# Pool-state staging and output rows moved through contiguous SBUF; gate one-hot construction widened to four tokens per instruction, built two steps ahead with PSUM scratch

A Trainium2 kernel in raw Bass, reviewed for correctness before it was run.

## The reference

~~~python
import jax, jax.numpy as jnp
from jax import lax
import numpy as np
D_MODEL = 2048
BATCH = 1
SEQ = 256
DEPTH = 1
DEC_BATCH = 8
DEC_SEQ = 4
PAST_LEN = 2048
PAGE_SIZE = 128
N_HEADS = 16
N_KV_HEADS = 4
HEAD_DIM = 64
Q_GROUP = N_HEADS // N_KV_HEADS
ATTN_WIDTH = N_HEADS * HEAD_DIM
KV_WIDTH = N_KV_HEADS * HEAD_DIM
WINDOW = 128
ATTN_BLOCK = 128
ROPE_THETA = 10000.0
POOL_WINDOWS = (2, 4, 8, 16)
N_POOL_GROUPS = 4
POOL_WIDTH = D_MODEL // 2
POOL_GROUP = POOL_WIDTH // N_POOL_GROUPS
POOL_OUT_GROUP = D_MODEL // N_POOL_GROUPS
POOL_HIST = max(POOL_WINDOWS) - 1
IN_WIDTH = ATTN_WIDTH + 2 * KV_WIDTH + POOL_WIDTH + 2 * D_MODEL
PEER_HEADS = 8
N_KEYS = 128
N_EXPERTS = N_KEYS * N_KEYS
D_KEY = 256
HALF_KEY = D_KEY // 2
PEER_TOPK = 16
PEER_CHUNK = 128
ALPHA = (2.0 * DEPTH) ** 0.25
BETA = (8.0 * DEPTH) ** -0.25
LN_EPS = 1e-5
NEG_INF = -1e30
kernel_name = 'hybrid_pool_swa_peer_decode_step'
def _layer_norm(x, g, b):
    xf = x.astype(jnp.float32)
    mu = jnp.mean(xf, axis=-1, keepdims=True)
    xc = xf - mu
    var = jnp.mean(xc * xc, axis=-1, keepdims=True)
    return (xc * lax.rsqrt(var + LN_EPS) * g.astype(jnp.float32) + b.astype(jnp.float32)).astype(x.dtype)
def _rope(x, pos):
    half = HEAD_DIM // 2
    inv = ROPE_THETA ** (-jnp.arange(half, dtype=jnp.float32) / half)
    ang = pos.astype(jnp.float32)[:, None] * inv[None, :]
    cos = jnp.cos(ang)[:, None, :]
    sin = jnp.sin(ang)[:, None, :]
    xf = x.astype(jnp.float32)
    x1, x2 = xf[..., :half], xf[..., half:]
    return jnp.concatenate([x1 * cos - x2 * sin, x2 * cos + x1 * sin], axis=-1).astype(x.dtype)
def _in_proj(x, w_in, b_in):
    B, T, _ = x.shape
    z = jnp.einsum('btd,de->bte', x, w_in) + b_in
    o1 = ATTN_WIDTH
    o2 = o1 + KV_WIDTH
    o3 = o2 + KV_WIDTH
    o4 = o3 + POOL_WIDTH
    o5 = o4 + D_MODEL
    q = z[..., :o1].reshape(B, T, N_HEADS, HEAD_DIM)
    k = z[..., o1:o2].reshape(B, T, N_KV_HEADS, HEAD_DIM)
    v = z[..., o2:o3].reshape(B, T, N_KV_HEADS, HEAD_DIM)
    u = z[..., o3:o4]
    g_pool = z[..., o4:o5]
    g_attn = z[..., o5:]
    return q, k, v, u, g_pool, g_attn
def _sink_attention(q, k, v, q_pos, k_pos, sinks):
    s = jnp.einsum('...qkgd,...skd->...kgqs', q, k).astype(jnp.float32) * (HEAD_DIM ** -0.5)
    dist = q_pos[..., :, None] - k_pos[..., None, :]
    valid = (k_pos[..., None, :] >= 0) & (dist >= 0) & (dist < WINDOW)
    s = jnp.where(valid[..., None, None, :, :], s, NEG_INF)
    sink = sinks.astype(jnp.float32).reshape(N_KV_HEADS, Q_GROUP)[:, :, None, None]
    m = jnp.maximum(jnp.max(s, axis=-1, keepdims=True), sink)
    p = jnp.exp(s - m)
    denom = jnp.sum(p, axis=-1, keepdims=True) + jnp.exp(sink - m)
    p = (p / denom).astype(v.dtype)
    return jnp.einsum('...kgqs,...skd->...qkgd', p, v)
def _attn_prompt(q, k, v, sinks):
    B, T = q.shape[:2]
    nb = T // ATTN_BLOCK
    pos = jnp.arange(T, dtype=jnp.int32)
    q = _rope(q, pos)
    k = _rope(k, pos)
    qb = q.reshape(B, nb, ATTN_BLOCK, N_KV_HEADS, Q_GROUP, HEAD_DIM)
    def band(a):
        prev = jnp.pad(a, ((0, 0), (ATTN_BLOCK, 0), (0, 0), (0, 0)))[:, :T]
        prev = prev.reshape(B, nb, ATTN_BLOCK, N_KV_HEADS, HEAD_DIM)
        cur = a.reshape(B, nb, ATTN_BLOCK, N_KV_HEADS, HEAD_DIM)
        return jnp.concatenate([prev, cur], axis=2)
    kb, vb = band(k), band(v)
    start = jnp.arange(nb, dtype=jnp.int32)[:, None] * ATTN_BLOCK
    q_pos = (start + jnp.arange(ATTN_BLOCK, dtype=jnp.int32)[None, :])[None]
    k_pos = (start - ATTN_BLOCK + jnp.arange(2 * ATTN_BLOCK, dtype=jnp.int32)[None, :])[None]
    o = _sink_attention(qb, kb, vb, q_pos, k_pos, sinks)
    return o.reshape(B, T, ATTN_WIDTH), k, v
def _attn_sample(q, k, v, cache_k, cache_v, sinks):
    DB, T = q.shape[:2]
    L = cache_k.shape[1]
    pos = PAST_LEN + jnp.arange(T, dtype=jnp.int32)
    q = _rope(q, pos)
    k = _rope(k, pos)
    k_all = jnp.concatenate([cache_k, k], axis=1)
    v_all = jnp.concatenate([cache_v, v], axis=1)
    k_pos = jnp.concatenate([PAST_LEN - L + jnp.arange(L, dtype=jnp.int32), pos])[None]
    q_pos = pos[None]
    qg = q.reshape(DB, T, N_KV_HEADS, Q_GROUP, HEAD_DIM)
    o = _sink_attention(qg, k_all, v_all, q_pos, k_pos, sinks)
    return o.reshape(DB, T, ATTN_WIDTH), k_all[:, -L:], v_all[:, -L:]
def _pool_mix(u_all, n_hist, first_pos, w_pool, pool_scale):
    B, L, _ = u_all.shape
    T = L - n_hist
    uf = u_all.astype(jnp.float32)
    cs = jnp.pad(jnp.cumsum(uf, axis=1), ((0, 0), (1, 0), (0, 0)))
    pos = first_pos + jnp.arange(T, dtype=jnp.int32)
    outs = []
    for g, w in enumerate(POOL_WINDOWS):
        lo, hi = g * POOL_GROUP, (g + 1) * POOL_GROUP
        ext = jnp.pad(cs[..., lo:hi], ((0, 0), (w - 1, 0), (0, 0)))
        wsum = ext[:, n_hist + w:L + w] - ext[:, n_hist:L]
        cnt = jnp.minimum(w, pos + 1).astype(jnp.float32)[None, :, None]
        outs.append(wsum / cnt - uf[:, n_hist:, lo:hi])
    d = jnp.stack(outs, axis=2).astype(u_all.dtype)
    y = jnp.einsum('btgc,gce->btge', d, w_pool) * pool_scale
    return y.reshape(B, T, D_MODEL)
def _merge(pool_br, attn_heads, g_pool, g_attn, w_attn_br, w_out):
    attn_br = jnp.einsum('bta,ad->btd', attn_heads, w_attn_br)
    m = jax.nn.sigmoid(g_pool) * pool_br + jax.nn.sigmoid(g_attn) * attn_br
    return jnp.einsum('btd,de->bte', m, w_out)
def _peer(h, w_query, sub_keys, peer_u, peer_v):
    shp = h.shape
    hf = h.reshape(-1, D_MODEL)
    n = hf.shape[0]
    n_chunks = -(-n // PEER_CHUNK)
    pad = n_chunks * PEER_CHUNK - n
    hp = jnp.pad(hf, ((0, pad), (0, 0))).reshape(n_chunks, PEER_CHUNK, D_MODEL)
    def chunk(xc):
        q = (xc @ w_query).reshape(PEER_CHUNK, PEER_HEADS, 2, HALF_KEY)
        s = jnp.einsum('chpe,hpne->chpn', q, sub_keys).astype(jnp.float32)
        ts, ti = lax.top_k(s, PEER_TOPK)
        cand = ts[:, :, 0, :, None] + ts[:, :, 1, None, :]
        cs, ci = lax.top_k(cand.reshape(PEER_CHUNK, PEER_HEADS, PEER_TOPK * PEER_TOPK), PEER_TOPK)
        i1 = jnp.take_along_axis(ti[:, :, 0], ci // PEER_TOPK, axis=-1)
        i2 = jnp.take_along_axis(ti[:, :, 1], ci % PEER_TOPK, axis=-1)
        idx = i1 * N_KEYS + i2
        gate = jax.nn.softmax(cs, axis=-1)
        a = jnp.einsum('cd,chkd->chk', xc, peer_u[idx])
        act = (jax.nn.gelu(a.astype(jnp.float32), approximate=False) * gate).astype(xc.dtype)
        return jnp.einsum('chk,chkd->cd', act, peer_v[idx])
    out = lax.map(chunk, hp).reshape(-1, D_MODEL)[:n]
    return out.reshape(shp)
def _post_norm_block(x, tok, ln1_g, ln1_b, w_query, sub_keys, peer_u, peer_v, ln2_g, ln2_b):
    h = _layer_norm(ALPHA * x + tok, ln1_g, ln1_b)
    return _layer_norm(ALPHA * h + _peer(h, w_query, sub_keys, peer_u, peer_v), ln2_g, ln2_b)
def setup_inputs(seed: int = 0) -> dict:
    key = jax.random.key(seed)
    ks = jax.random.split(key, 24)
    f32 = jnp.float32
    buf = min(WINDOW, PAST_LEN)
    nrm = lambda k, shape, scale: jax.random.normal(k, shape, f32) * scale
    return {
        'x_prompt': nrm(ks[0], (BATCH, SEQ, D_MODEL), 1.0),
        'x_sample': nrm(ks[1], (DEC_BATCH, DEC_SEQ, D_MODEL), 1.0),
        'cache_k': nrm(ks[2], (DEC_BATCH, buf, N_KV_HEADS, HEAD_DIM), 1.0),
        'cache_v': nrm(ks[3], (DEC_BATCH, buf, N_KV_HEADS, HEAD_DIM), 1.0),
        'state_pool': nrm(ks[4], (DEC_BATCH, POOL_HIST, POOL_WIDTH), 1.0),
        'w_in': nrm(ks[5], (D_MODEL, IN_WIDTH), D_MODEL ** -0.5),
        'b_in': nrm(ks[6], (IN_WIDTH,), 0.02),
        'attn_sinks': nrm(ks[7], (N_HEADS,), 0.5),
        'w_attn_br': nrm(ks[8], (ATTN_WIDTH, D_MODEL), ATTN_WIDTH ** -0.5),
        'w_pool': nrm(ks[9], (N_POOL_GROUPS, POOL_GROUP, POOL_OUT_GROUP), POOL_GROUP ** -0.5),
        'pool_scale': 1.0 + nrm(ks[10], (N_POOL_GROUPS, POOL_OUT_GROUP), 0.1),
        'w_out': nrm(ks[11], (D_MODEL, D_MODEL), BETA * D_MODEL ** -0.5),
        'ln1_g': 1.0 + nrm(ks[12], (D_MODEL,), 0.02),
        'ln1_b': nrm(ks[13], (D_MODEL,), 0.02),
        'w_query': nrm(ks[14], (D_MODEL, PEER_HEADS * D_KEY), D_MODEL ** -0.5),
        'sub_keys': nrm(ks[15], (PEER_HEADS, 2, N_KEYS, HALF_KEY), HALF_KEY ** -0.5),
        'peer_u': nrm(ks[16], (N_EXPERTS, D_MODEL), D_MODEL ** -0.5),
        'peer_v': nrm(ks[17], (N_EXPERTS, D_MODEL), BETA),
        'ln2_g': 1.0 + nrm(ks[18], (D_MODEL,), 0.02),
        'ln2_b': nrm(ks[19], (D_MODEL,), 0.02),
    }
def reference(x_prompt, x_sample, cache_k, cache_v, state_pool, w_in, b_in, attn_sinks, w_attn_br,
              w_pool, pool_scale, w_out, ln1_g, ln1_b, w_query, sub_keys, peer_u, peer_v, ln2_g, ln2_b):
    x = x_prompt
    for _ in range(DEPTH):
        q, k, v, u, g_pool, g_attn = _in_proj(x, w_in, b_in)
        attn_p, k_rot, v_p = _attn_prompt(q, k, v, attn_sinks)
        pool_p = _pool_mix(u, 0, 0, w_pool, pool_scale)
        tok = _merge(pool_p, attn_p, g_pool, g_attn, w_attn_br, w_out)
        x = _post_norm_block(x, tok, ln1_g, ln1_b, w_query, sub_keys, peer_u, peer_v, ln2_g, ln2_b)
        L_p = min(WINDOW, x.shape[1])
        k_win_prompt = k_rot[:, -L_p:]
        v_win_prompt = v_p[:, -L_p:]
        pool_hist_prompt = u[:, -POOL_HIST:]
    y_prompt = x
    x = x_sample
    for _ in range(DEPTH):
        q, k, v, u, g_pool, g_attn = _in_proj(x, w_in, b_in)
        attn_s, k_win_sample, v_win_sample = _attn_sample(q, k, v, cache_k, cache_v, attn_sinks)
        u_all = jnp.concatenate([state_pool, u], axis=1)
        pool_s = _pool_mix(u_all, state_pool.shape[1], PAST_LEN, w_pool, pool_scale)
        tok = _merge(pool_s, attn_s, g_pool, g_attn, w_attn_br, w_out)
        x = _post_norm_block(x, tok, ln1_g, ln1_b, w_query, sub_keys, peer_u, peer_v, ln2_g, ln2_b)
        pool_hist_sample = u_all[:, -POOL_HIST:]
    y_sample = x
    return (y_prompt, y_sample, k_win_prompt, v_win_prompt, pool_hist_prompt, k_win_sample, v_win_sample, pool_hist_sample)
_drawn_inputs = setup_inputs
def setup_inputs(seed=0):
    import zlib
    import numpy as np
    out = dict(_drawn_inputs(seed))
    spreads = {}
    factors = {'b_in': 2.763, 'attn_sinks': 8.0, 'ln2_g': 2.841, 'ln2_b': 2.912}
    for name, (base, spread) in spreads.items():
        noise = np.random.default_rng([zlib.crc32(name.encode()), seed]).standard_normal(out[name].shape)
        drawn = base * np.exp(spread * noise) if base else spread * noise
        out[name] = __import__('jax').numpy.asarray(drawn.astype(out[name].dtype))
    for name, factor in factors.items():
        out[name] = (out[name] * factor).astype(out[name].dtype)
    return out
~~~

## The kernel before

This version passed the check below.

Parts that the change does not touch are left out, as marked.

~~~python
from contextlib import ExitStack
import numpy as np
import concourse.bass as bass
from concourse import mybir
F32 = mybir.dt.float32
F32R = mybir.dt.float32r
U32 = mybir.dt.uint32
ALU = mybir.AluOpType
ACT = mybir.ActivationFunctionType
AX_X = mybir.AxisListType.X
P = 128
D = 2048
SEQ = 256
DB, DS = 8, 4
NS = DB * DS
T = SEQ + NS
PAST = 2048
HEADS, KVH, HD = 16, 4, 64
QG = HEADS // KVH
AW, KW = HEADS * HD, KVH * HD
WIN = 128
PW = D // 2
HIST = 15
PG = 4
PH, NK, HK, TOPK = 8, 128, 128, 16
ALPHA = 2.0 ** 0.25
EPS = 1e-5
NEG = -1e30
SCALE = HD ** -0.5
KT = D // P
HU = KT * P // 2
CH = 3
NHALF = 2 * PH
PHASES = {"u": (8, 1), "kv": (4, 1), "q": (8, 1), "gates": (32, 1), "pool": (2, 8), "attn": (8, 2),
# ... lines 35 to 41 left out
UNITS = _u
ACT_EV0 = {"u": 0, "kv": 8, "q": 12, "gates": 20, "query": 52, "peer_u": 68}
DVE_EV0 = {"pool": 0, "attn": 16, "out": 32, "peer_v": 48}
SAMPLE_UNITS = 8
HEAD_UNITS = (32 - SAMPLE_UNITS) // QG
POOL_PAIRS = (range(1, 4), range(1, 8))
AFFINE = (0, 12)
BLOCKS = 16
BEFORE, WITH = 5, 9
TOKS = T // (WITH * 8)
TG = TOKS * 8
CONST = {}
# ... lines 54 to 58 left out
CONSTS = _c
VEC = {}
# ... lines 61 to 65 left out
VECS = _c
def const_table():
# ... lines 68 to 73 left out
    pos = np.concatenate([np.arange(SEQ), PAST + np.tile(np.arange(DS), DB)]).astype(np.float32)
    ang = (pos[None, :] * inv.astype(np.float32)[:, None]).astype(np.float32)
    put("cos", np.tile(np.cos(ang), (4, 1)))
    put("sin", np.tile(np.sin(ang), (4, 1)))
# ... lines 78 to 89 left out
class Tally:
    def __init__(self, sem):
        self.sem, self.base, self.k = sem, 0, 0
    def inc(self, instruction):
        instruction.then_inc(self.sem, 1)
        self.k += 1
# ... lines 96 to 102 left out
def layer(nc, xT, w_in, w_pool, w_attn, w_out, w_query, keysT, peer_u, peer_v, vecs, consts,
# ... lines 104 to 106 left out
    with ctx:
        def sb(name, shape, dt=F32):
            return ctx.enter_context(nc.sbuf_tensor(name, shape, dt))
        def sem(name):
            return ctx.enter_context(nc.semaphore(name))
        a_dram = nc.dram_tensor("gelu_scratch", (2 * BLOCKS, P, 4 * T), F32, kind="Internal").ap()
        g_dram = nc.dram_tensor("gate_scratch", (BLOCKS, P, WITH, 8 * TG), F32, kind="Internal").ap()
# ... lines 114 to 116 left out
        R = sb("R", [P, KT, T])
# ... lines 118 to 123 left out
        with (nc.sbuf_tensor("g_stage", [P, 2, P, TG], F32) as gs,
              nc.sbuf_tensor("gate_T", [P, T], F32) as gT,
              nc.sbuf_tensor("gate_hi", [P, T], F32R) as gh,
              nc.sbuf_tensor("gate_lo", [P, T], F32R) as gl):
# ... lines 128 to 131 left out
        with (nc.sbuf_tensor("arena_head", [P, head], F32),
              nc.sbuf_tensor("onehots", [P, 2, 3, TOKS, P], F32R) as OH):
            pass
        F = sb("F", [P, (212863 - 4 * (6 * KT * P + 5 * KT * T + VECS + CONSTS + P)) // 4 - 64])
        def carve(off, *shape):
            n = int(np.prod(shape))
            assert off + n <= F.shape[1], (off, shape, F.shape)
            ap = F[:, off:off + n]
            names = "abcd"[:len(shape)]
            if len(shape) > 1:
                ap = ap.rearrange(f"p ({' '.join(names)}) -> p {' '.join(names)}",
                                  **dict(zip(names, shape)))
            return ap, off + n
        GG, o_front = carve(0, 32, T)
        UP, o = carve(o_front, 8, 16 + SEQ)
        US, o = carve(o, 8, DB, 20)
        PT = []
        for _ in range(2):
            t1, o = carve(o, 2, 16 + SEQ)
            t2, o = carve(o, 2, DB, 20)
            PT.append((t1, t2))
        PD, o = carve(o, 2, T)
        QK = R[:, 0:8, :]
        K2 = R[:, 8:10, :]
        V2 = R[:, 10:12, :]
        KK = R[:, 10:12, :]
        RT = [R[:, 12:16, :], None]
        QD = R[:, 12:16, :].rearrange("p a t -> p (a t)")[:, 0:2 * DB * 64].rearrange(
            "p (h b n) -> p h b n", h=2, b=DB)
        RT[1], _ = carve(o_front + 8 * (16 + SEQ) + 8 * DB * 20, 4, T)
        KC, o = carve(o_front, 2, DB, P)
        VC, o = carve(o, DB, KW)
        CS, o2 = carve(o_front + 2 * DB * P + DB * KW, 4, P)
        SM, o2 = carve(o2, 4, 2 * WIN)
        VN, o2 = carve(o2, 2, KW)
        VS, o2 = carve(o2, KW)
        SX, o2 = carve(o2, 4, 8)
        QW, o2 = carve(o2, 2, QG, NS)
        PS, o = carve(o_front, 2, 4, P)
        QS, o = carve(o, 2, T)
        SP_, o = carve(o, 4, 2 * WIN)
        SUMS = GG[:, 22:26, :].rearrange("p (k j) t -> p k j t", k=2)
        SQ = GG[:, 26:28, :]
        VAR, RSTD, TMP, MEAN = (GG[:, 28 + n, :] for n in range(4))
# ... lines 176 to 199 left out
        ps = ctx.enter_context(nc.psum_tensor("ps", [P, 8, 512], F32))
        SB4 = ps[:, 2:6, :]
        TB = ps[:, 6, :]
        OB = ps[:, 7, :]
        LNP = (OB[:, 0:T], ps[:, 2, 0:T])
        HO = (OB[:, 0:256], OB[:, 256:512])
# ... lines 206 to 229 left out
        h_pt, h_ptc, h_pv, h_oh, h_ol = (sem(n) for n in (
            "h_probs_turned", "h_probs_copied", "h_pv", "h_o_hi", "h_o_lo"))
        m_split = sem("merged_split")
        ln_pe, ln_dve, n_aff, n_hi, n_lo = (sem(n) for n in (
            "ln_pe", "ln_dve", "ln_scaled", "h_hi", "h_lo"))
        n_full, y_affine = sem("h_ready"), sem("y_affine_by_dve")
        ln_mean, ln_pcentred = sem("ln_mean"), sem("ln_centred_by_pool")
        ln_centred, ln_var, ln_sqrt, y_normed = (sem(n) for n in (
            "ln_centred", "ln_variance", "ln_sqrt", "y_normed"))
        sc_ev = sem("key_scores_copied")
        r_pe, r_exp_in, r_exp, r_idx = (sem(n) for n in (
            "route_pe", "route_shifted", "route_exp", "route_choices"))
        oh_ready, g_ev, g_stored = sem("onehots_ready"), sem("gates_evicted"), sem("gates_stored")
        a_stored = [sem("gelu_stored_0"), sem("gelu_stored_1")]
        blk_in = [sem("block_in_0"), sem("block_in_1")]
        act_ready, y_init = sem("gated_ready"), sem("y_init")
        stored, u_stored, kv_stored = sem("outputs_stored"), sem("u_stored"), sem("kv_stored")
        ones_set = sem("ones_set")
        block = ctx.enter_context(nc.Block())
        def bc(ap, axis, n):
            a = ap.unsqueeze(axis)
            shape = list(a.shape)
            shape[axis] = n
            return a.broadcast_to(shape)
        def block_piece(sp, b, s, n, i=None):
            if n < 2:
                dst, src = AB[:, s, 4 * n:4 * n + 4, :].rearrange("p e t -> p (e t)"), \
                    a_dram[bass.ds(2 * b + n, 1)].rearrange("a p n -> p (a n)")
            else:
                w = slice(0, 5) if n == 2 else slice(5, WITH)
                dst, src = GB[:, s, w, :], g_dram[bass.ds(b, 1), :, w, :].rearrange("a p w n -> p (a w) n")
            if n == 0 and i is not None:
                sp.wait_ge(act_ready, 8 * (2 * i + s + 1))
                for m in range(2):
                    sp.wait_ge(a_stored[m], 16 * (2 * i + s + 3) + 1)
            sp.dma_start(dst, src).then_inc(blk_in[s], 16)
        def gate_bank(j, t):
            return ps[:, 2 + 2 * (j % 2) + t // 2, 256 * (t % 2):256 * (t % 2) + 256].rearrange(
                "p (s e) -> p s e", s=2)
        def own_rows(t, odd):
            return t[64 * odd:64 * odd + 64, 8:16, SEQ:T].rearrange("p (a n) t -> p a n t", a=2)
        def own_cols(odd):
            return OB[64 * odd:64 * odd + 64, :].rearrange("p (a g n t) -> p a g n t", a=2, g=2, n=QG)[:, :, odd]
        def o_tiles(t, m, c):
            return t[:, 8:16, c * P:c * P + P].rearrange("p (a b) t -> p a b t", a=2)[
                :, :, bass.ds(m, 1), :].rearrange("p a b t -> p a (b t)")
        def norm_first(ve, own, link, n, done, take):
            def pair(i):
                return R[:, 2 * i:2 * i + 2, :] if isinstance(i, int) else R[:, bass.ds(2 * i, 2), :]
# ... lines 279 to 320 left out
            ve.wait_ge(ln_dve, 4 * n + 3)
            ve.tensor_tensor(SQ[:, 1], R[:, 15, :], R[:, 15, :], ALU.mult).then_inc(ln_dve, 1)
        def norm_last(ve, link, n):
            by_pool = [2 * p + j for p in POOL_PAIRS[n] for j in range(2)]
# ... lines 325 to 351 left out
            for e in range(KT):
# ... lines 353 to 356 left out
                else:
                    ve.wait_ge(ln_centred, affs[1] + own_tiles.index(e) + 1)
                ve.tensor_tensor(R[:, e, :], R[:, e, :], RSTD, ALU.mult).then_inc(n_aff, 1)
                if e - 2 >= AFFINE[n]:
                    affine(e - 2)
            for e in range(KT - 2, KT):
                affine(e)
        def norm_pool(pool, n):
            pool.wait_ge(ln_mean, n + 1)
            for p in POOL_PAIRS[n]:
                r = R[:, 2 * p:2 * p + 2, :]
                pool.tensor_tensor(r, r, bc(MEAN, 1, 2), ALU.subtract).then_inc(ln_pcentred, 1)
        def norm_act(act, n):
            act.wait_ge(ln_var, n + 1)
# ... lines 371 to 381 left out
        def values(pe, c, probs):
            for g in range(KVH):
                r = slice(64 * (g % 2), 64 * (g % 2) + 64)
                out = HO[c][r, P * (g // 2):P * (g // 2) + P]
                for kb, pr in enumerate(probs):
                    last = pe.matmul(out, VN[:, kb, g * HD:g * HD + HD], pr[:, g, :],
                                     start=(kb == 0), stop=(kb == len(probs) - 1))
            return last
        @block.sync
        def _(sp):
            def load(src, u0, i, j):
                for h in range(2):
                    sp.wait_ge(lo_ready, 2 * (u0 + j) + h - 3 + i * 4)
                    sp.dma_start(raw[:, j % 2, h * HU:h * HU + HU], src[:, h * HU:h * HU + HU])\
                        .then_inc(loaded[2 * (j % 2) + h], 16)
            def stream(src, u0, n, first=0):
                with sp.Fori(0, n // 2) as i:
                    for j in range(2):
                        load(src[first + 2 * i + j], u0, i, j)
            for n in range(4):
                sp.dma_start(R[:, 4 * n:4 * n + 4, :], xT[:, 4 * n:4 * n + 4, :]).then_inc(x_loaded[n], 16)
                if n in (0, 1):
                    for j in range(2):
                        sp.dma_start(raw[:, j, n * HU:n * HU + HU], w_in[j, :, n * HU:n * HU + HU])\
                            .then_inc(loaded[2 * j + n], 16)
            sp.dma_start(vec[:, :], vecs).then_inc(vec_in, 16)
            sp.wait_ge(lo_ready, 3)
            stream(w_in, 2, 2, first=2)
            sp.dma_start(cst[:, :], consts).then_inc(consts_in, 16)
            sp.dma_start(UP[:, :, 0:16], stT[:, 0:8, 0:16]).then_inc(state_in, 16)
            sp.dma_start(US[:, :, :, 0:16], stT[:, :, 16:16 + DB * 16].rearrange("p a (b s) -> p a b s", b=DB))\
                .then_inc(state_in, 16)
            stream(w_in, 4, 20, first=4)
            sp.wait_ge(d_split, PG)
            sp.wait_ge(u_stored, 32)
            sp.wait_ge(q_rope, 1)
            sp.dma_start(KC, kcT).then_inc(caches_in, 16)
            sp.dma_start(VC, vc).then_inc(caches_in, 16)
            stream(w_in, 24, 28, first=24)
            for n in range(2):
                load(w_pool[n], UNIT0["pool"], 0, n)
            stream(w_attn, UNIT0["attn"], 8)
            sp.wait_ge(h_pv, 2 * QG)
            sp.wait_ge(kv_stored, 32)
            sp.dma_start(R[:, :, :], xT).then_inc(x_again, 16)
            stream(w_out, UNIT0["out"], 8)
            sp.wait_ge(m_split, KT)
            sp.dma_start(SK, keysT).then_inc(keys_in, 16)
            stream(w_out, UNIT0["out"] + 8, 8, first=8)
            stream(w_query, UNIT0["query"], 16)
            stream(peer_u, UNIT0["peer_u"], (BLOCKS - 1) * 8)
            sp.wait_ge(g_stored, 64 * WITH + 65)
            for n in range(2):
                sp.wait_ge(a_stored[n], 33)
# ... lines 436 to 480 left out
        def _(act):
            def hi(phase, i, j):
# ... lines 483 to 485 left out
                for h in range(2):
                    act.wait_ge(loaded[2 * k + h], 16 * (UNIT0[phase] // 2 + (j + 1) // 2 + 1) + i * 8)
                    s = slice(h * HU, h * HU + HU)
                    act.activation(wh[:, k, s], raw[:, k, s], ACT.Copy).then_inc(hi_ready, 1)
            def wait_out(phase, n):
                act.wait_ge(outs_done, OUT0[phase] + n + 2)
# ... lines 492 to 499 left out
            for n in range(4):
                act.wait_ge(x_loaded[n], 16)
                act.activation(ah[:, 4 * n:4 * n + 4, :], R[:, 4 * n:4 * n + 4, :], ACT.Copy).then_inc(x_hi, 1)
                if n in (0, 1):
                    for j in range(2):
                        act.wait_ge(loaded[2 * j + n], 16)
                        s = slice(n * HU, n * HU + HU)
                        act.activation(wh[:, j, s], raw[:, j, s], ACT.Copy).then_inc(hi_ready, 1)
            act.wait_ge(vec_in, 16)
            def ev_u(i, j):
                wait_out("u", i + j)
                bias = V("b_in")[:, bass.ds(i + j, 1)]
                act.activation(UP[:, bass.ds(i + j, 1), 16:16 + SEQ], ps[:, j:j + 1, 0:SEQ], ACT.Identity, bias=bias)
                act.activation(US[:, bass.ds(i + j, 1), :, 16:20].rearrange("p a b s -> p (a b) s"),
                               ps[:, j, SEQ:T].rearrange("p (b s) -> p b s", b=DB),
                               ACT.Identity, bias=bias).then_inc(ev_act, 1)
            hi("u", 0, 1)
            for j in range(2):
                ev_u(0, j)
            units("u", 6, 2, ev_u)
            act.wait_ge(ev_act, 8)
            act.dma_start(uT, UP[:, :, 16 + SEQ - HIST:]).then_inc(u_stored, 16)
            act.dma_start(us, US[:, :, :, 16:20]).then_inc(u_stored, 16)
            act.wait_ge(x_lo, 4)
            def ev_kv(i, j):
                wait_out("kv", i + j)
                act.activation(R[:, bass.ds(8 + i + j, 1), :], ps[:, j:j + 1, 0:T], ACT.Identity,
                               bias=V("b_in")[:, bass.ds(8 + i + j, 1)]).then_inc(ev_act, 1)
            def ev_q(i, j):
                wait_out("q", i + j)
                act.activation(R[:, bass.ds(i + j, 1), :], ps[:, j:j + 1, 0:T], ACT.Identity,
                               bias=V("b_in")[:, bass.ds(12 + i + j, 1)]).then_inc(ev_act, 1)
            def ev_gate(i, j):
                wait_out("gates", i + j)
                act.activation(GG[:, bass.ds(i + j, 1), :], ps[:, j % 2:j % 2 + 1, 0:T], ACT.Sigmoid,
                               bias=V("b_in")[:, bass.ds(20 + i + j, 1)]).then_inc(ev_act, 1)
            units("kv", 4, 0, ev_kv)
            units("q", 8, 0, ev_q)
            act.wait_ge(k_rope, 1)
            act.dma_start(kT, K2).then_inc(kv_stored, 16)
            act.dma_start(vT, V2).then_inc(kv_stored, 16)
            for j in range(SAMPLE_UNITS):
                if j == 0:
                    act.wait_ge(v_turned, 1)
                    act.wait_ge(d_split, PG)
                    act.activation(VN, TB.rearrange("p (a b) -> p a b", a=2), ACT.Copy).then_inc(v_copied, 1)
                    act.activation(VS[0:NS, :], OB[0:NS, 0:KW], ACT.Copy).then_inc(v_copied, 1)
                if j == 3:
                    act.wait_ge(sc_cache, 1)
                    act.activation(CS, ps[:, 2, :].rearrange("p (a b) -> p a b", a=4), ACT.Copy)\
                        .then_inc(sc_copied, 1)
                if j == 5:
                    act.wait_ge(s_sm, 2)
                    act.activation(SM[:, :, 0:WIN + NS], SM[:, :, 0:WIN + NS], ACT.Exp).then_inc(s_exp, 1)
                    act.activation(SX[:, 1, 0:4], SX[:, 1, 0:4], ACT.Exp).then_inc(s_exp, 1)
                if j == 6:
                    act.wait_ge(s_pt, 1)
                    act.activation(CS, TB.rearrange("p (a b) -> p a b", a=4), ACT.Copy).then_inc(s_ptc, 1)
                    act.activation(SM[0:NS, 0:2, :].rearrange("p a b -> p (a b)"),
                                   ps[0:NS, 2, :], ACT.Copy).then_inc(s_ptc, 1)
                hi("gates", 0, j)
                if j == 7:
                    act.wait_ge(s_pv, 1)
                    for odd in range(2):
                        act.activation(own_rows(bh, odd), own_cols(odd), ACT.Copy).then_inc(s_oh, 1)
                ev_gate(0, j)
            def attn_out(m, c):
# ... lines 567 to 569 left out
            with act.Fori(0, QG) as m:
                first = SAMPLE_UNITS + HEAD_UNITS * m
                for j in range(HEAD_UNITS):
# ... lines 573 to 579 left out
                    if j in (3, 4, 5):
                        n = j - 3
                        act.wait_ge(h_pt, 3 * m + n + 1)
                        dst = (CS, PS[:, 0], PS[:, 1])[n]
                        act.activation(dst, TB.rearrange("p (a b) -> p a b", a=4), ACT.Copy).then_inc(h_ptc, 1)
                    hi("gates", first, j)
                    if j == 5:
# ... lines 587 to 602 left out
            def ev_query(i, j):
                wait_out("query", i + j)
                act.activation(QT[:, j, :], ps[:, j, 0:T], ACT.Copy).then_inc(ev_act, 1)
            ev_query(0, 0)
            hi("query", 0, 1)
            ev_query(0, 1)
            units("query", 14, 2, ev_query)
            def ev_peer(i, j):
                wait_out("peer_u", 8 * i + j)
                if j % 4 == 0:
                    act.wait_ge(a_stored[j // 4], 16 * i + 1)
                act.activation(ST[:, j // 4, j % 4, :], ps[:, j % 2, 0:T], ACT.Gelu).then_inc(ev_act, 1)
            def store_half(i, half):
                act.wait_ge(ev_act, ACT_EV0["peer_u"] + 8 * i + 4 * half + 4)
                act.dma_start(a_dram[2 * i + half], ST[:, half, :, :].rearrange("p e t -> p (e t)"))\
                    .then_inc(a_stored[half], 16)
            def store_gates(w, n):
                if n == 0:
                    act.wait_ge(g_ev, 8 * w + 9)
                    act.wait_ge(g_stored, 64 * w + 65)
                act.dma_start(g_dram[4 * n:4 * n + 4, :, bass.ds(w, 1), :].rearrange("b p w n -> p b (w n)"),
                              gs[:, bass.ds(w % 2, 1), 32 * n:32 * n + 32, :].rearrange(
                                  "p a (b e) t -> p b (a e t)", b=4)).then_inc(g_stored, 16)
            def peer_block(i, w=None):
                for j in range(8):
                    hi("peer_u", 8 * i, j)
# ... lines 629 to 633 left out
                store_half(i, 1)
            act.wait_ge(sc_ev, NHALF + 2)
            with act.Fori(0, BEFORE - 1) as i:
                peer_block(i)
# ... lines 638 to 651 left out
            for e in range(AFFINE[1]):
                act.wait_ge(n_aff, KT + e + 1)
                act.activation(R[:, e, :], R[:, e, :], ACT.Identity, scale=V("g2")[:, e:e + 1],
                               bias=V("b2")[:, e:e + 1]).then_inc(y_normed, 1)
        @block.vector
        def _(ve):
            own = Tally(dve)
            def link(instruction):
                ve.wait_ge(dve, own.inc(instruction))
            for s in (h_prob, h_ol, g_ev):
                ve.sem_inc(s, 1)
            ve.memset(tiny[:, :], 0.0)
            ve.memset(ones[:, :], 1.0 / D).then_inc(ones_set, 1)
            ve.wait_ge(ones_set, 1)
            for n in range(4):
                ve.wait_ge(x_hi, n + 1)
                s = slice(4 * n, 4 * n + 4)
                ve.tensor_tensor(al[:, s, :], R[:, s, :], ah[:, s, :].bitcast(F32), ALU.subtract).then_inc(x_lo, 1)
            ve.wait_ge(ev_act, 8)
            ve.wait_ge(consts_in, 16)
            ve.wait_ge(state_in, 32)
            ratio = C("ratio").rearrange("p (g s) -> p g s", g=PG)
            for g in range(PG):
                t = slice(2 * g, 2 * g + 2)
                src = (UP[:, t], US[:, t])
                for level in range(g + 1):
                    step = 1 << level
                    lo = 2 * step
                    dst = PT[level % 2]
                    ve.tensor_tensor(dst[0][:, :, lo:], src[0][:, :, lo:], src[0][:, :, lo - step:-step], ALU.add)
                    link(ve.tensor_tensor(dst[1][:, :, :, lo:], src[1][:, :, :, lo:],
                                          src[1][:, :, :, lo - step:-step], ALU.add))
                    src = dst
                link(ve.tensor_tensor(src[0][:, :, 16:32], src[0][:, :, 16:32], bc(ratio[:, g, :], 1, 2), ALU.mult))
                w = 1.0 / (2 << g)
                ve.scalar_tensor_tensor(out=PD[:, :, 0:SEQ], in0=src[0][:, :, 16:], scalar=w,
                                        in1=UP[:, t, 16:], op0=ALU.mult, op1=ALU.subtract)
                for k in range(2):
                    last = ve.scalar_tensor_tensor(
                        out=PD[:, k, SEQ:T].rearrange("p (b s) -> p b s", b=DB), in0=src[1][:, k, :, 16:],
                        scalar=w, in1=US[:, 2 * g + k, :, 16:], op0=ALU.mult, op1=ALU.subtract)
                link(last)
                link(ve.tensor_copy(bh[:, t, :], PD))
# ... lines 695 to 753 left out
            for odd in range(2):
                ve.tensor_tensor(own_rows(bl, odd), own_cols(odd), own_rows(bh, odd).bitcast(F32), ALU.subtract)\
                    .then_inc(s_ol, 1)
            join_halves(QS, lambda r, half: R[r, half:half + 1, :]).then_inc(h_q, 1)
            with ve.Fori(0, QG) as m:
                own.start(m, 2 * 6)
                sink = V("sink")[:, bass.ds(4 * m, 4)]
                for c, n in ((0, WIN), (1, 2 * WIN)):
# ... lines 762 to 767 left out
                    softmax(buf, n, sink, x, h_sm)
                join_halves(QS, lambda r, half: R[r, bass.ds(2 * m + 2 + half, 1), :]).then_inc(h_q, 1)
                for c, n in ((0, WIN), (1, 2 * WIN)):
                    divide(SM if c == 0 else SP_, n, slice(4 * c, 4 * c + 4), h_exp, 4 * m + 2 * c + 2, h_prob)
# ... lines 772 to 776 left out
            for o in range(16):
                ve.wait_ge(outs_done, OUT0["pool"] + o + 2)
                ve.scalar_tensor_tensor(out=GG[:, o, :], in0=ps[:, o % 2, 0:T], scalar=V("scale")[:, o:o + 1],
                                        in1=GG[:, o, :], op0=ALU.mult, op1=ALU.mult).then_inc(ev_dve, 1)
            ve.wait_ge(ev_dve, 16)
            with ve.Fori(0, 8) as i:
                own.start(i, 2 * 2)
                for j in range(2):
                    o = 2 * i + j
                    ve.wait_ge(outs_done, OUT0["attn"] + o + 2)
                    ve.tensor_tensor(GG[:, bass.ds(16 + o, 1), :], ps[:, j:j + 1, 0:T],
                                     GG[:, bass.ds(16 + o, 1), :], ALU.mult).then_inc(ev_dve, 1)
                    ve.wait_ge(ev_dve, DVE_EV0["attn"] + o + 1)
                    link(ve.tensor_tensor(GG[:, bass.ds(o, 1), :], GG[:, bass.ds(16 + o, 1), :],
# ... lines 791 to 796 left out
            def take_out(i, j):
# ... lines 798 to 800 left out
                ve.scalar_tensor_tensor(out=r, in0=r, scalar=ALPHA, in1=ps[:, j:j + 1, 0:T],
                                        op0=ALU.mult, op1=ALU.add).then_inc(ev_dve, 1)
            ve.wait_ge(m_split, KT)
            norm_first(ve, own, link, 0, DVE_EV0["out"], take_out)
            norm_last(ve, link, 0)
            ve.wait_ge(n_lo, KT // 2)
            ve.tensor_scalar(R[:, :, :], R[:, :, :], ALPHA, None, ALU.mult).then_inc(y_init, 1)
            ve.sem_inc(sc_ev, 1)
            ve.memset(SC[:, 2], 0.0).then_inc(sc_ev, 1)
            ve.wait_ge(sc_ev, 2)
            with ve.Fori(0, NHALF // 2) as i:
                for j in range(2):
                    ve.wait_ge(r_pe, 2 * i + j + 1)
                    ve.tensor_copy(SC[:, 0:2, bass.ds(2 * i + j, 1), :].rearrange("p c a n -> p c (a n)"),
                                   ps[:, 2 + j, 0:256].rearrange("p (c n) -> p c n", c=2))
                    ve.tensor_copy(SC[0:NS, 2, bass.ds(2 * i + j, 1), :], ps[0:NS, 2 + j, 256:384].unsqueeze(1))\
                        .then_inc(sc_ev, 1)
            ve.wait_ge(sc_ev, NHALF + 2)
            def hold(mark):
                ve.wait_ge(dve, mark)
                ve.tensor_copy(tiny[:, 1:2], tiny[:, 0:1])
            def top16(scores, best, index):
# ... lines 823 to 829 left out
                hold(stage(lambda c: ve.max(best[c][:, 8:16], scores[c])))
                ve.wait_ge(dve, stage(lambda c: ve.max_index(index[c][:, 8:16], best[c][:, 8:16], scores[c])))
            with ve.Fori(0, NHALF) as i:
                own.start(i, 1 + 15)
# ... lines 834 to 842 left out
            with ve.Fori(0, PH) as h:
# ... lines 844 to 853 left out
                ve.tensor_copy(CI[:, :, bass.ds(h, 1), :].rearrange("p c a n -> p c (a n)").bitcast(U32),
                               LI.bitcast(U32)).then_inc(r_idx, 1)
                ve.wait_ge(r_idx, NHALF + h + 1)
                own.stop(PH)
            link(ve.tensor_copy(CS1, CV[:, :, :, 0:1]))
# ... lines 859 to 865 left out
            link(ve.tensor_copy(X2, I2.bitcast(U32)))
            iota16 = C("iota")[:, 0:16]
            for c in range(CH):
                for half, (x, out) in enumerate(((X1, I1), (X2, I2))):
                    e4 = E4.rearrange("p (h k) j -> p h k j", h=PH)
                    ks = bc(bc(iota16, 1, PH), 2, TOPK)
                    link(ve.tensor_tensor(e4, bc(x[:, c], 3, 16), ks, ALU.is_equal))
                    names = TI[:, c].rearrange("p (h s) j -> p s h j", s=2)[:, half]
                    link(ve.tensor_tensor(e4, e4, bc(names, 2, TOPK), ALU.mult))
                    link(ve.tensor_reduce(out[:, c].rearrange("p h k -> p (h k)"), E4, AX_X, ALU.add))
            ve.wait_ge(r_exp, 1)
            link(ve.tensor_reduce(flat(CS1).rearrange("p a b -> p (a b)"), flat(CV), AX_X, ALU.add))
            link(ve.reciprocal(CS1, CS1))
            ve.tensor_tensor(flat(GA), flat(CV), flat(CS1).broadcast_to([P, CH * PH, TOPK]), ALU.mult)\
                .then_inc(r_idx, 1)
            for n, dst in enumerate((I1T, I2T, gT[:, :])):
                ve.wait_ge(r_pe, NHALF + n + 1)
                link(ve.tensor_copy(dst, ps[:, 4 + n, 0:T]))
            link(ve.tensor_copy(gh[:, :], gT[:, :]))
            link(ve.tensor_tensor(gl[:, :], gT[:, :], gh[:, :].bitcast(F32), ALU.subtract))
            iota = C("iota")
            with ve.Fori(0, WITH) as i:
                own.start(i, 8)
                for j in range(8):
                    n = 8 * i + j
                    ve.wait_ge(r_pe, NHALF + 3 + n - 1)
                    for t in range(TOKS):
                        tok = bass.ds(TG * i + TOKS * j + t, 1)
                        ve.tensor_scalar(OH[:, j % 2, 0, t, :], iota, I2T[:, tok], None, ALU.is_equal)
                        for half, g in enumerate((gh, gl)):
                            last = ve.tensor_scalar(OH[:, j % 2, 1 + half, t, :], iota, I1T[:, tok],
                                                    g[:, tok].bitcast(F32), ALU.is_equal, ALU.mult)
                    last.then_inc(oh_ready, 1)
                    ve.wait_ge(r_pe, NHALF + 3 + n + 1)
                    if j == 0:
                        ve.wait_ge(g_stored, 64 * i + 1)
                    both = ps[:, 2 + 2 * (j % 2):4 + 2 * (j % 2), :].rearrange("p b (t s e) -> p (b t) s e", t=2, s=2)
                    link(ve.tensor_copy(GS, both[:, :, 1, :]))
                    ve.tensor_tensor(gs[:, bass.ds(i % 2, 1), :, TOKS * j:TOKS * j + TOKS].rearrange(
                                         "p a e t -> p t (a e)"), both[:, :, 0, :], GS, ALU.add).then_inc(g_ev, 1)
                own.stop(WITH)
            def gate(s, e):
                a = AB[:, s, e, :].rearrange("p (w t) -> p w t", w=WITH)
                g = GB[:, s].rearrange("p w (e t) -> p w e t", e=8)[:, :, e, :]
                link(ve.tensor_tensor(a, a, g, ALU.mult))
                link(ve.tensor_copy(ah[:, 8 * s + e, :], AB[:, s, e, :]))
                ve.tensor_tensor(al[:, 8 * s + e, :], AB[:, s, e, :], ah[:, 8 * s + e, :].bitcast(F32),
                                 ALU.subtract).then_inc(act_ready, 1)
            def take(o, j, i):
                ve.wait_ge(outs_done, OUT0["peer_v"] + i + o + 2)
                ve.tensor_tensor(R[:, j, :], R[:, j, :], ps[:, o % 2, 0:T], ALU.add).then_inc(ev_dve, 1)
            ve.wait_ge(g_ev, 8 * WITH + 1)
            ve.wait_ge(blk_in[0], 64)
            for e in range(8):
                gate(0, e)
            ve.wait_ge(y_init, 1)
            def v_block(i, s):
                ve.wait_ge(blk_in[1 - s], 64 * (i + s + 1))
                ve.wait_ge(outs_done, OUT0["peer_v"] + 32 * i + 16 * s + 1)
# ... lines 925 to 934 left out
            def take_last(i, j):
                o = 2 * i + j
                r = R[:, bass.ds(o, 1), :] if not isinstance(i, int) else R[:, o:o + 1, :]
                ve.wait_ge(outs_done, OUT0["peer_v"] + 16 * (BLOCKS - 1) + o + 2)
                ve.tensor_tensor(r, r, ps[:, j:j + 1, 0:T], ALU.add).then_inc(ev_dve, 1)
            ve.wait_ge(act_ready, 8 * BLOCKS)
            norm_first(ve, own, link, 1, DVE_EV0["peer_v"] + 16 * (BLOCKS - 1), take_last)
            norm_last(ve, link, 1)
        @block.tensor
        def _(pe):
            def product(bank, slot, tiles, mh, ml, u, m_wait=None):
                out = ps[:, bank, 0:T]
                for n, (t, k) in enumerate(tiles):
# ... lines 948 to 962 left out
            FULL = [(k, k) for k in range(KT)]
            def unit(phase, evicted, ev0, i, j, mh, ml, m_wait=None):
                pe.wait_ge(evicted, ev0 + i + j - 1)
                product(j % 2, j % 2, FULL, mh, ml, UNIT0[phase] + i + j, m_wait)
# ... lines 967 to 973 left out
            def together(u0, mh, ml, come, groups):
                passes = ((wh, mh), (wh, ml), (wl, mh))
                def step(j, k, n):
# ... lines 977 to 979 left out
                    if n != 1 and k % 8 == 0:
                        mark = 2 * (k // 8) + j if u0 == 0 else 2 * (u0 + j) + k // 8
                        pe.wait_ge(hi_ready if n == 0 else lo_ready, mark + 1)
                    last = pe.matmul(ps[:, j, 0:T], w[:, j, k * P:k * P + P], m[:, k, :],
                                     start=(k == 0 and n == 0), stop=(k == KT - 1 and n == 2))
# ... lines 985 to 1101 left out
            with pe.Fori(0, 4) as i:
                for j in range(2):
                    pairs("attn", 2 * i, j, lambda k: bh[:, 8 + k, :], lambda k: bl[:, 8 + k, :])
            def out_unit(i, j, m_wait=None):
                unit("out", ev_dve, DVE_EV0["out"], i, j, a_op(ah), a_op(al), m_wait=m_wait)
            out_unit(0, 0, m_wait=(m_split, 1))
# ... lines 1108 to 1117 left out
            def key_scores(l, j):
# ... lines 1119 to 1121 left out
                for c, n in ((0, P), (1, P), (2, NS)):
                    last = pe.matmul(ps[0:n, 2 + j:3 + j, c * P:c * P + P], QT[:, j, c * P:c * P + n], rhs,
                                     start=True, stop=True)
                last.then_inc(r_pe, 1)
            for j in range(2):
                pe.wait_ge(ev_act, ACT_EV0["query"] + j - 1)
# ... lines 1128 to 1145 left out
            for j in range(8):
                if j == 7:
                    pe.wait_ge(r_idx, NHALF + PH + 1)
                    for src, dst in ((I1, ps[:, 4, :]), (I2, ps[:, 5, :]), (GA, ps[:, 6, :])):
                        for c, n in ((0, P), (1, P), (2, NS)):
                            last = pe.transpose(dst[:, c * P:c * P + n],
                                                src[0:n, c].rearrange("p h k -> p (h k)"), ident[0:n, 0:n])
                        last.then_inc(r_pe, 1)
                u_unit(8 * (BEFORE - 1), j)
            with pe.Fori(0, WITH) as i:
                for j in range(8):
                    n = 8 * i + j
                    pe.wait_ge(oh_ready, n + 1)
                    if j >= 2:
                        pe.wait_ge(g_ev, n)
                    else:
                        pe.wait_ge(g_ev, 8 * i + 1)
                    for t in range(TOKS):
                        last = pe.matmul(gate_bank(j, t), OH[:, j % 2, 0, t, :], OH[:, j % 2, 1:3, t, :],
                                         start=True, stop=True)
                    last.then_inc(r_pe, 1)
                    u_unit(8 * (BEFORE + i), j)
            with pe.Fori(BEFORE + WITH, BLOCKS) as i:
# ... lines 1169 to 1192 left out
def kernel(x_prompt, x_sample, cache_k, cache_v, state_pool, w_in, b_in, attn_sinks, w_attn_br,
# ... lines 1194 to 1238 left out
    args = [nc.dram_tensor(f"in_{k}", a.shape, F32, kind="ExternalInput").ap() for k, a in ins.items()]
    args += [nc.dram_tensor(f"out_{k}", s, F32, kind="ExternalOutput").ap() for k, s in outs.items()]
# ... lines 1241 to 1255 left out
~~~

## The change

The change removes short-run DMAs from the pooling phase. The state arrives as one contiguous load into idle gate rows and VectorE scatters it, while ScalarE gathers the pool-history and sample-`u` rows into contiguous buffers before they are stored. In routing, twelve small per-token `tensor_scalar` instructions per step become four wide `tensor_tensor` instructions over broadcast operands, with the iota and the first-name mask held in PSUM banks 7 and 6. One-hots for step n+2 are built during step n, so TensorE always has the next batch ready.

~~~diff
--- before.py
+++ after.py
@@ -150,8 +150,11 @@
             t1, o = carve(o, 2, 16 + SEQ)
             t2, o = carve(o, 2, DB, 20)
             PT.append((t1, t2))
         PD, o = carve(o, 2, T)
+        SIN = GG[:, 20:24, :].rearrange("p a t -> p (a t)").rearrange("p (a n) -> p a n", a=8)
+        UOUT = GG[:, 30, 0:8 * NS]
+        HOUT = GG[:, 31, 0:8 * HIST]
         QK = R[:, 0:8, :]
         K2 = R[:, 8:10, :]
         V2 = R[:, 10:12, :]
         KK = R[:, 10:12, :]
@@ -244,8 +247,9 @@
         blk_in = [sem("block_in_0"), sem("block_in_1")]
         act_ready, y_init = sem("gated_ready"), sem("y_init")
         stored, u_stored, kv_stored = sem("outputs_stored"), sem("u_stored"), sem("kv_stored")
         ones_set = sem("ones_set")
+        u_rows, state_set = sem("u_rows_gathered"), sem("pool_state_set")
         block = ctx.enter_context(nc.Block())
         def bc(ap, axis, n):
             a = ap.unsqueeze(axis)
             shape = list(a.shape)
@@ -407,11 +411,9 @@
             sp.dma_start(vec[:, :], vecs).then_inc(vec_in, 16)
             sp.wait_ge(lo_ready, 3)
             stream(w_in, 2, 2, first=2)
             sp.dma_start(cst[:, :], consts).then_inc(consts_in, 16)
-            sp.dma_start(UP[:, :, 0:16], stT[:, 0:8, 0:16]).then_inc(state_in, 16)
-            sp.dma_start(US[:, :, :, 0:16], stT[:, :, 16:16 + DB * 16].rearrange("p a (b s) -> p a b s", b=DB))\
-                .then_inc(state_in, 16)
+            sp.dma_start(SIN, stT).then_inc(state_in, 16)
             stream(w_in, 4, 20, first=4)
             sp.wait_ge(d_split, PG)
             sp.wait_ge(u_stored, 32)
             sp.wait_ge(q_rope, 1)
@@ -517,10 +519,12 @@
             for j in range(2):
                 ev_u(0, j)
             units("u", 6, 2, ev_u)
             act.wait_ge(ev_act, 8)
-            act.dma_start(uT, UP[:, :, 16 + SEQ - HIST:]).then_inc(u_stored, 16)
-            act.dma_start(us, US[:, :, :, 16:20]).then_inc(u_stored, 16)
+            act.activation(HOUT.rearrange("p (a s) -> p a s", a=8), UP[:, :, 16 + SEQ - HIST:], ACT.Copy)\
+                .then_inc(u_rows, 1)
+            act.activation(UOUT.rearrange("p (a s) -> p a s", a=8 * DB),
+                           US[:, :, :, 16:20].rearrange("p a b s -> p (a b) s"), ACT.Copy).then_inc(u_rows, 1)
             act.wait_ge(x_lo, 4)
             def ev_kv(i, j):
                 wait_out("kv", i + j)
                 act.activation(R[:, bass.ds(8 + i + j, 1), :], ps[:, j:j + 1, 0:T], ACT.Identity,
@@ -532,11 +536,15 @@
             def ev_gate(i, j):
                 wait_out("gates", i + j)
                 act.activation(GG[:, bass.ds(i + j, 1), :], ps[:, j % 2:j % 2 + 1, 0:T], ACT.Sigmoid,
                                bias=V("b_in")[:, bass.ds(20 + i + j, 1)]).then_inc(ev_act, 1)
+            act.wait_ge(u_rows, 2)
+            act.dma_start(uT, HOUT.rearrange("p (a s) -> p a s", a=8)).then_inc(u_stored, 16)
+            act.dma_start(us, UOUT.rearrange("p (a b s) -> p a b s", a=8, b=DB)).then_inc(u_stored, 16)
             units("kv", 4, 0, ev_kv)
             units("q", 8, 0, ev_q)
             act.wait_ge(k_rope, 1)
+            act.wait_ge(u_stored, 32)
             act.dma_start(kT, K2).then_inc(kv_stored, 16)
             act.dma_start(vT, V2).then_inc(kv_stored, 16)
             for j in range(SAMPLE_UNITS):
                 if j == 0:
@@ -666,11 +674,15 @@
             for n in range(4):
                 ve.wait_ge(x_hi, n + 1)
                 s = slice(4 * n, 4 * n + 4)
                 ve.tensor_tensor(al[:, s, :], R[:, s, :], ah[:, s, :].bitcast(F32), ALU.subtract).then_inc(x_lo, 1)
+            ve.memset(UP[:, :, 0:16], 0.0).then_inc(state_set, 1)
+            ve.wait_ge(state_in, 16)
+            ve.tensor_copy(US[:, :, :, 0:16], SIN[:, :, 16:].rearrange("p a (b s) -> p a b s", b=DB))\
+                .then_inc(state_set, 1)
             ve.wait_ge(ev_act, 8)
             ve.wait_ge(consts_in, 16)
-            ve.wait_ge(state_in, 32)
+            ve.wait_ge(state_set, 2)
             ratio = C("ratio").rearrange("p (g s) -> p g s", g=PG)
             for g in range(PG):
                 t = slice(2 * g, 2 * g + 2)
                 src = (UP[:, t], US[:, t])
@@ -882,29 +894,46 @@
                 ve.wait_ge(r_pe, NHALF + n + 1)
                 link(ve.tensor_copy(dst, ps[:, 4 + n, 0:T]))
             link(ve.tensor_copy(gh[:, :], gT[:, :]))
             link(ve.tensor_tensor(gl[:, :], gT[:, :], gh[:, :].bitcast(F32), ALU.subtract))
-            iota = C("iota")
-            with ve.Fori(0, WITH) as i:
-                own.start(i, 8)
+            e1, marks = ps[:, 6, :].rearrange("p (t e) -> p t e", t=TOKS), {}
+            iotas = ps[:, 7, :].rearrange("p (t e) -> p t e", t=TOKS)
+            link(ve.tensor_copy(iotas, bc(C("iota"), 1, TOKS)))
+            def spread(t, i, j):
+                return t[:, bass.ds(TG * i + TOKS * j, TOKS)].unsqueeze(2).broadcast_to([P, TOKS, P])
+            def first_names(i, j):
+                marks["e1"] = own.inc(ve.tensor_tensor(e1, iotas, spread(I1T, i, j), ALU.is_equal))
+            def one_hots(i, j):
+                ve.tensor_tensor(OH[:, j % 2, 0], iotas, spread(I2T, i, j), ALU.is_equal)
+                ve.wait_ge(dve, marks["e1"])
+                for half, g in enumerate((gh, gl)):
+                    last = ve.tensor_tensor(OH[:, j % 2, 1 + half], e1, spread(g, i, j).bitcast(F32), ALU.mult)
+                last.then_inc(oh_ready, 1)
+            def gate_step(i, j, ahead):
+                n = 8 * i + j
+                ve.wait_ge(r_pe, NHALF + 3 + n + 1)
+                both = ps[:, 2 + 2 * (j % 2):4 + 2 * (j % 2), :].rearrange("p b (t s e) -> p (b t) s e", t=2, s=2)
+                copied = own.inc(ve.tensor_copy(GS, both[:, :, 1, :]))
+                if ahead:
+                    first_names(*ahead)
+                if j == 0:
+                    ve.wait_ge(g_stored, 64 * i + 1)
+                ve.wait_ge(dve, copied)
+                to = gs[:, bass.ds(i % 2, 1)] if not isinstance(i, int) else gs[:, i % 2:i % 2 + 1]
+                ve.tensor_tensor(to[:, :, :, TOKS * j:TOKS * j + TOKS].rearrange("p a e t -> p t (a e)"),
+                                 both[:, :, 0, :], GS, ALU.add).then_inc(g_ev, 1)
+                if ahead:
+                    one_hots(*ahead)
+            for j in range(2):
+                first_names(0, j)
+                one_hots(0, j)
+            with ve.Fori(0, WITH - 1) as i:
+                own.start(i, 16)
                 for j in range(8):
-                    n = 8 * i + j
-                    ve.wait_ge(r_pe, NHALF + 3 + n - 1)
-                    for t in range(TOKS):
-                        tok = bass.ds(TG * i + TOKS * j + t, 1)
-                        ve.tensor_scalar(OH[:, j % 2, 0, t, :], iota, I2T[:, tok], None, ALU.is_equal)
-                        for half, g in enumerate((gh, gl)):
-                            last = ve.tensor_scalar(OH[:, j % 2, 1 + half, t, :], iota, I1T[:, tok],
-                                                    g[:, tok].bitcast(F32), ALU.is_equal, ALU.mult)
-                    last.then_inc(oh_ready, 1)
-                    ve.wait_ge(r_pe, NHALF + 3 + n + 1)
-                    if j == 0:
-                        ve.wait_ge(g_stored, 64 * i + 1)
-                    both = ps[:, 2 + 2 * (j % 2):4 + 2 * (j % 2), :].rearrange("p b (t s e) -> p (b t) s e", t=2, s=2)
-                    link(ve.tensor_copy(GS, both[:, :, 1, :]))
-                    ve.tensor_tensor(gs[:, bass.ds(i % 2, 1), :, TOKS * j:TOKS * j + TOKS].rearrange(
-                                         "p a e t -> p t (a e)"), both[:, :, 0, :], GS, ALU.add).then_inc(g_ev, 1)
-                own.stop(WITH)
+                    gate_step(i, j, (i, j + 2) if j < 6 else (i + 1, j - 6))
+                own.stop(WITH - 1)
+            for j in range(8):
+                gate_step(WITH - 1, j, (WITH - 1, j + 2) if j < 6 else None)
             def gate(s, e):
                 a = AB[:, s, e, :].rearrange("p (w t) -> p w t", w=WITH)
                 g = GB[:, s].rearrange("p w (e t) -> p w e t", e=8)[:, :, e, :]
                 link(ve.tensor_tensor(a, a, g, ALU.mult))
~~~

## The check

The check is the build for the chip, then a run in the instruction-level simulator with its race detector on. The run must end, and the outputs must be finite and agree with the reference within bounds. The ways it can end:

A. it passes
B. a data race: two accesses to the same memory (SBUF, PSUM or DRAM) that nothing orders, a PSUM bank conflict among them
C. a semaphore race: a wait that different increments can meet, or an increment or clear that is not ordered with a wait and can change what the wait sees
D. deadlock or hang: instructions wait on each other for ever, whether the build finds the cycle, the simulator stops, or the run times out
E. NaN or inf turns up in an output or on the way
F. wrong values: finite, but they differ from the reference by more than the check allows
G. a read of memory that was never written or still holds another tile's data, or an access out of bounds
H. the build refuses the kernel: no space, an operand or instruction that the hardware rules do not allow, or a check of the builder such as low-precision accumulation
I. the chip stops the program with an error

## The review, before the run

**One-hot buffers (least trust).** `gate_step` for step n opens with `ve.wait_ge(r_pe, NHALF + 3 + n + 1)`, so batch n has finished reading `OH[:, j % 2]`. Only then does `one_hots` for n+2 write that slot, since both `j + 2` and `j - 6` keep the parity of j. The prologue fills both slots after `r_pe` reached `NHALF + 3`, so the transposes that read `I1`, `I2` and `GA` are done.

**Counts.** One-hots number 2 + 8·8 + 6 = 72, which matches PE's waits up to `oh_ready` 72. Evictions number 64 + 8 = 72 plus the initial 1, which meets `ve.wait_ge(g_ev, 8 * WITH + 1)`. The last look-ahead in the loop has i = 7, so tokens run to 32·8 + 4 + 4 = 264. The tail ends at 288 = T.

**Tally.** Each trip adds 8 × (one `GS` copy + one `e1`) = 16, matching `own.start(i, 16)`. `own.stop(WITH - 1)` covers 8 trips. `marks["e1"]` is always consumed in the same step that set it, so the symbolic base is right.

**Same-engine hazards.** The Trainium skill (VectorE page) says the drain does not make a read-after-write safe. Both such places wait: `ve.wait_ge(dve, copied)` before `GS` is read, and `ve.wait_ge(dve, marks["e1"])` before `e1` is read. `iotas`, `I1T`, `I2T`, `gh` and `gl` are all written under `link`. Overwriting `e1` after its last read is an in-order write after read, as the old loop already did with `GS`.

**PSUM.** Gate matmuls use banks 2–5 and peer_u uses 0–1. Bank 6 last held the `GA` transpose, which VectorE read before writing `e1`. Bank 7 was used by the first norm, long finished; the second norm comes after this VectorE work. The Trainium skill (PSUM page) allows one PSUM tensor input per VectorE instruction and 4-byte writes. Each new instruction has at most one PSUM input, and `e1` and `iotas` are F32.

**Deadlock.** Eviction n needs batch n, which needs one-hots from step n−2. The `g_stored` wait at j = 0 asks for the same stores as before, and PE is now blocked less. PE's stronger wait at j = 0 needs eviction n−1, which depends only on batch n−1.

**State staging.** `SIN` has 4·288/8 = 144 = 16 + 8·16 columns, the layout implied by the old slices of `stT`. One DMA gives 16, matching `ve.wait_ge(state_in, 16)`. VectorE issues the `al` splits before that wait, and SP needs only `lo_ready` from units 0 and 1 to reach the DMA, so nothing cycles. `state_set` 2 orders the memset and copy before pooling. Zero history for the prompt agrees with the reference's `jnp.pad`. Gate rows 20–23 are written by ScalarE after its `d_split` wait, so after `SIN` was read.

**Output rows.** `HOUT` uses 120 and `UOUT` 256 of 288 columns. ScalarE reads `UP` and `US` after `ev_act` 8 and starts the DMAs after `u_rows` 2. `act.wait_ge(u_stored, 32)` precedes every gate write to rows 30 and 31. SP's `u_stored` wait still protects `UP` and `US` from `KC` and `VC`. Element order matches `uT` and `us`.

**Numerics.** `is_equal` gives exact 0 or 1. Multiplying by the already rounded `gh` or `gl` is exact, so the F32R one-hots equal the old ones.

**Remaining doubt.** `spread(g, i, j).bitcast(F32)` bitcasts a zero-stride view at a register offset. The sizes are equal, so a refusal is unlikely, but the shown lines do not prove it. Another wait on `state_in` 32 in unshown code would hang; none is visible and VectorE was the natural only consumer.

A 0.87, B 0.03, C 0.02, D 0.02, E 0.005, F 0.01, G 0.01, H 0.03, I 0.005

Forecast: A.

## The result

The version failed with a data race.

~~~text
RaceCondition: Single-core race (core 0)
WRITE(ps) without proper synchronization with prior op READ(ps) which is DVE instruction #1036, but this WRITE is only synchronized with DVE instructions through #1033.
Prior Instruction I-3255 : DVE TensorTensor out=[dt.float32r@onehots_set+1024:[[3072, 128], [1, 512]]] in=[dt.float32@ps_set+3072:[[4096, 128], [1, 512]], dt.float32@gate_lo_set:[[288, 128], [1, 4], [0, 128]]] op=AluOpType.mult  update:S[onehots_ready]++1
Current Instruction I-3256 : DVE TensorTensor out=[dt.float32@ps_set+3072:[[4096, 128], [1, 512]]] in=[dt.float32@ps_set+3584:[[4096, 128], [1, 512]], dt.float32@F_set+14596:[[16231, 128], [1, 4], [0, 128]]] op=AluOpType.is_equal  update:S[dve_order]++1
~~~

## The repair

A later version passed the same check. Against the failing version:

~~~diff
--- before.py
+++ after.py
@@ -895,29 +895,32 @@
                 link(ve.tensor_copy(dst, ps[:, 4 + n, 0:T]))
             link(ve.tensor_copy(gh[:, :], gT[:, :]))
             link(ve.tensor_tensor(gl[:, :], gT[:, :], gh[:, :].bitcast(F32), ALU.subtract))
             e1, marks = ps[:, 6, :].rearrange("p (t e) -> p t e", t=TOKS), {}
             iotas = ps[:, 7, :].rearrange("p (t e) -> p t e", t=TOKS)
             link(ve.tensor_copy(iotas, bc(C("iota"), 1, TOKS)))
             def spread(t, i, j):
                 return t[:, bass.ds(TG * i + TOKS * j, TOKS)].unsqueeze(2).broadcast_to([P, TOKS, P])
             def first_names(i, j):
+                if not isinstance(i, int) or 8 * i + j:
+                    ve.wait_ge(oh_ready, 8 * i + j)
                 marks["e1"] = own.inc(ve.tensor_tensor(e1, iotas, spread(I1T, i, j), ALU.is_equal))
             def one_hots(i, j):
                 ve.tensor_tensor(OH[:, j % 2, 0], iotas, spread(I2T, i, j), ALU.is_equal)
                 ve.wait_ge(dve, marks["e1"])
                 for half, g in enumerate((gh, gl)):
                     last = ve.tensor_tensor(OH[:, j % 2, 1 + half], e1, spread(g, i, j).bitcast(F32), ALU.mult)
                 last.then_inc(oh_ready, 1)
             def gate_step(i, j, ahead):
                 n = 8 * i + j
                 ve.wait_ge(r_pe, NHALF + 3 + n + 1)
                 both = ps[:, 2 + 2 * (j % 2):4 + 2 * (j % 2), :].rearrange("p b (t s e) -> p (b t) s e", t=2, s=2)
+                ve.wait_ge(g_ev, n + 1)
                 copied = own.inc(ve.tensor_copy(GS, both[:, :, 1, :]))
                 if ahead:
                     first_names(*ahead)
                 if j == 0:
                     ve.wait_ge(g_stored, 64 * i + 1)
                 ve.wait_ge(dve, copied)
                 to = gs[:, bass.ds(i % 2, 1)] if not isinstance(i, int) else gs[:, i % 2:i % 2 + 1]
                 ve.tensor_tensor(to[:, :, :, TOKS * j:TOKS * j + TOKS].rearrange("p a e t -> p t (a e)"),
                                  both[:, :, 0, :], GS, ALU.add).then_inc(g_ev, 1)
~~~

## Which parts matter

Each of these was run through the same check:

- only the part of the repair at lines 904 to 904 (from `marks["e1"] = own.inc(ve.tensor_tensor(e1, iotas, spread(I1T, i, j), A`) of the failing version: failed with a data race ("RaceCondition: Single-core race (core 0) / WRITE(F) without proper synchronization with prior op READ(F) which is DVE instruction #1043, but this WRITE is only synchronized with DVE instructions through #1042. / Prior Instruction I-3295 : DVE TensorTensor out=[dt.float32@g_stage_set:R[DVE_tmp_3302][[8192, 128], [1, 4], [32, 128]]] in=[dt.float32@ps_set+1024:[[4096, 128], [256, 4], [1, 128]], dt.float32@F_set+15168:[[16231, 128], [1, 512]]] op=AluOpType.add  update:S[gates_evicted]++1")
- only the part of the repair at lines 915 to 915 (from `copied = own.inc(ve.tensor_copy(GS, both[:, :, 1, :]))`) of the failing version: failed with a data race, as before

## Why

**The fault.** `first_names` overwrites `e1`, PSUM bank 6, with no wait for the last reader of its previous contents. That reader is the second multiply in `one_hots`, which reads `e1` and increments `oh_ready`. The only waits around it look at earlier instructions. `ve.wait_ge(dve, marks["e1"])` covers the instruction that wrote `e1`, not the two multiplies that follow.

**How the message arises.** The race is in the prologue, `for j in range(2): first_names(0, j); one_hots(0, j)`. The pass at j = 0 issues four VectorE instructions:
- #1033: the `e1` write.
- #1034: the I2 one-hot.
- #1035: the multiply by `gh`.
- #1036: the multiply by `gl`.

I-3255 reads `ps_set+3072`, and 3072 / 512 is bank 6. It reads `gate_lo_set` at offset 0, so at token 0. It writes `onehots_set+1024`, which is slot 0, part 2. That is #1036.

I-3256 writes `ps_set+3072` from bank 7, so it is `first_names(0, 1)`. The last wait before it was on the mark of #1033, hence "synchronized with DVE instructions through #1033".

The same gap exists in the loop. In step n, `r_pe` shows that batch n was consumed, so its one-hots were finished. But `e1` was last read for batch n+1.

**A second fault hidden behind the first.** `GS` is overwritten by step n's copy while step n-1's add may still read it. In the old loop, one-hots n came after add n-1 on VectorE. The path from `oh_ready` through PE to `ve.wait_ge(r_pe, NHALF + 3 + n + 1)` therefore covered that add. Building two steps ahead moves one-hots n into step n-2, so the path now reaches only add n-2. At j = 0 PE's wait on `g_ev` `8 * i + 1` still covers add n-1; at the other j nothing does.

The run with only the `oh_ready` wait shows this race. Counting on:
- The j = 1 prologue pass is #1037 to #1040.
- Step 0 is the copy #1041, the names #1042 and the add #1043.

The message names #1043, synchronised through #1042, which is the next `marks["e1"]` wait. The current instruction is not printed. By this count it is the `GS` copy of step 1.

**The repair.** `ve.wait_ge(oh_ready, 8 * i + j)` before batch m = 8i + j requires all one-hots of batches 0 to m-1, so the last reads of `e1` are complete. Only m = 0 skips it. `ve.wait_ge(g_ev, n + 1)` requires the initial 1 plus n evictions, so add n-1 is complete.

Both waits are on completion increments carried by the last instruction that reads each buffer, so they order the accesses and do not merely silence the check. Each is needed: with either one alone the check still fails with a data race. With only the `g_ev` wait it fails "as before", because the prologue race comes before any `gate_step`.

**Unrelated.** The repair leaves the state staging, the output rows, the broadcast operands and the token arithmetic as they were, and the later version passed.

**Not settled.** Whether VectorE ever lets a later write overtake an earlier instruction's read is not shown. Tying the two waits to `dve` marks instead of `oh_ready` and `g_ev` would also be an ordering; not run.

## On a chip

Nothing shown settles it: the Trainium skill's VectorE page measures stale data for same-engine reads after writes with no wait, but gives no measurement for a write that follows an earlier instruction's read, which is the pattern here. The VectorE queue is strict FIFO, so the harm may never appear, but that same queue order does not make a read after a write safe; the only objection shown is the checker's.

## The review in hindsight

The step that went wrong is "Overwriting `e1` after its last read is an in-order write after read, as the old loop already did with `GS`." It assumed that program order on VectorE is enough for a write after a read, and that the old loop relied on that.

The old loop did not. Its `ve.wait_ge(r_pe, NHALF + 3 + n + 1)` stood between one-hots n and the `GS` copy. Those one-hots were issued after add n-1, so the wait covered that add through PE. The same `GS` overwrite lost its cover, at every j but 0, when the one-hots moved two steps ahead.

The review listed the waits for `GS` and `e1` only as read-after-write, and never asked which wait came after the last reader. Listing the four instructions of one prologue pass would have shown it: `ve.wait_ge(dve, marks["e1"])` stops at the first of them, and nothing waits on the two multiplies before the next `first_names`. The older code was a hint too: in the selection over `E4`, the `tensor_reduce` that last reads it is under `link` before `e4` is written again.

The step counts, tally and bank assignment in the review were sound and none of them was the fault. Case B was given 0.03.

## What to carry to other kernels

For each scratch buffer that one engine writes, reads and writes again, find the wait that follows the last read, even when all three are on the same engine. A wait on the buffer's writer says nothing about its readers. When work is moved ahead in a pipeline, recheck every reuse whose order came from a round trip through another engine, because a semaphore that used to be downstream of the last reader may now be upstream of it. After the first race is fixed, look for a second: here each wait alone still failed.
